# A change to a kernel

A Trainium2 kernel in raw Bass. Each change is traced through the code before it is run; then its result is given, and at the end why.

## The inputs

From the reference program:

~~~python
D_MODEL = 1024
BATCH = 1
SEQ = 256
DEPTH = 1
CHUNK = 64
Q_BLOCK = 128
MIX_WIDTH = D_MODEL
POOL_WIDTH = MIX_WIDTH // 2
POOL_WINDOWS = (2, 4, 8, 16)
POOL_GROUPS = len(POOL_WINDOWS)
POOL_GROUP_DIM = POOL_WIDTH // POOL_GROUPS
ATTN_WIDTH = MIX_WIDTH - POOL_WIDTH
DIFF_HEAD_DIM = 64
V_HEAD_DIM = 2 * DIFF_HEAD_DIM
N_DIFF_HEADS = ATTN_WIDTH // V_HEAD_DIM
IN_WIDTH = POOL_WIDTH + 3 * ATTN_WIDTH
D_FF = 2816
CONV_WIDTH = 3
ROPE_THETA = 10000.0
EPS = 1e-6
D_MIX = 2 * D_MODEL
SSD_WIDTH = D_MIX // 2
SSD_HEAD_DIM = 64
SSD_HEADS = SSD_WIDTH // SSD_HEAD_DIM
SSD_GROUPS = 2
SSD_STATE = 128
SSD_CONV = 4
SSD_XBC = SSD_WIDTH + 2 * SSD_GROUPS * SSD_STATE
ML_WIDTH = D_MIX - SSD_WIDTH
ML_HEADS = 8
ML_HEAD_DIM = ML_WIDTH // ML_HEADS
ML_CONV = 4
IN_COLS = (SSD_WIDTH + SSD_XBC + SSD_HEADS) + (4 * ML_WIDTH + 2 * ML_HEADS)
MOE_GROUPS = 4
EXPERTS_PER_GROUP = 8
N_EXPERTS = MOE_GROUPS * EXPERTS_PER_GROUP
TOP_K = 2
D_EXPERT = D_MODEL // 2
STAB_INIT = -1e30
def setup_inputs(seed=0):
    out = dict(first_inputs(seed))
    for name, value in second_inputs(seed + 1).items():
        if name != "x":
            out[name + "_2"] = value
    return out
def setup_inputs(seed=0):
    import zlib
    import numpy as np
    out = dict(_drawn_inputs(seed))
    spreads = {}
    factors = {'lambda_k2': 4.926,
     'conv_b': 2.695,
     'ml_conv_b_2': 3.43,
     'ml_i_bias_2': 64.0,
     'ml_norm_w_2': 12.517,
     'router_e_b_2': 24.151,
     'norm_f_w_2': 8.023,
     'lambda_q1': 3.803,
     'ssd_conv_b_2': 4.544,
     'ssd_norm_w_2': 4.34,
     'norm2_w_2': 3.085,
     'router_g_b_2': 5.183}
    for name, (base, spread) in spreads.items():
        noise = np.random.default_rng([zlib.crc32(name.encode()), seed]).standard_normal(out[name].shape)
        drawn = base * np.exp(spread * noise) if base else spread * noise
        out[name] = __import__('jax').numpy.asarray(drawn.astype(out[name].dtype))
    for name, factor in factors.items():
        out[name] = (out[name] * factor).astype(out[name].dtype)
    return out
~~~

## The kernel

This version passes the check below. Parts that the changes do not touch are left out, as marked.

~~~python
from contextlib import ExitStack
import numpy as np
import concourse.bass as bass
from concourse import mybir
P = 128
T = 2
S = 256
D = 1024
ALU = mybir.AluOpType
ACT = mybir.ActivationFunctionType
F32 = mybir.dt.float32
F32R = mybir.dt.float32r
# ... lines 13 to 19 left out
HL = 3
PC = 2048
NT = 5
NS = 128 * NT
# ... lines 24 to 61 left out
        for part in range(2):
# ... lines 63 to 88 left out
NSC = 64 ** -0.5
# ... lines 90 to 92 left out
def numbered(names):
    return {n: i + 1 for i, n in enumerate(names)}
COL = numbered([(s, j) for s in ("mix", "attn", "ffn", "n1", "ssd0", "ssd1", "ml0", "ml1")
                for j in range(4 if s in ("mix", "ffn", "n1") else 2)])
P_CUM = numbered(["sums", "turned", "max"])
V_CUM = numbered(["bias", "rows", "max", "nmx"])
# ... lines 99 to 107 stand in the diff
MLS = [4, 5, 4, 5, 4, 5, 4, 4]
MLY = [5, 4, 5, 4, 5, 4, 5, 5]
MIXB = [2, 3, 5, 7]
SPB = {1: 0, 2: 4}
GATB = [7, 0, 1, 2, 3, 4, 5, 6]
# ... lines 113 to 116 left out
X_COLS = numbered([(c, t) for c in range(2) for t in range(T)])
X_ADDS = numbered([(n, t) for n in ("wm0", "wm1", "we0", "we1") for t in range(T)])
FT0 = numbered([("up", g) for g in range(NG)] + [("xbc", c) for c in range(6)]
# ... lines 120 to 138 left out
PI = {n: i for i, n in enumerate(PIECES)}
# ... lines 140 to 166 left out
        self.sem, self.n = sem, 0
    def up(self):
        self.n += 1
        return self.sem
def bc(ap, *shape):
    return ap.broadcast_to(list(shape))
def build(nc, a, out):
    ctx = ExitStack()
    with ctx:
        def sb(name, *shape, dt=F32):
            return ctx.enter_context(nc.sbuf_tensor(name, [P, *shape], dt))
        def sem(name):
            return ctx.enter_context(nc.semaphore("s_" + name))
        raw = [sb(f"raw{i}", PC) for i in range(RAW)]
        WH = [sb(f"WH{i}", PC, dt=F32R) for i in range(HL)]
        WL = [sb(f"WL{i}", PC, dt=F32R) for i in range(HL)]
        HTH, HTL = sb("HTH", 8, S, dt=F32R), sb("HTL", 8, S, dt=F32R)
        MXH, MXL = sb("MXH", 8, S, dt=F32R), sb("MXL", 8, S, dt=F32R)
# ... lines 185 to 188 left out
        X = sb("X", T, D)
        H = sb("H", T, D)
        TMP = sb("TMP", 2, 512)
        CV = sb("CV", 4, S)
# ... lines 193 to 195 left out
        bank = [ctx.enter_context(nc.psum_tensor(f"bank{i}", [P, 512], F32)) for i in range(8)]
# ... lines 197 to 202 left out
        cvf = CV[:, :, :].rearrange("p a b -> p (a b)")
        def const(name, n, at=0):
            return cn[:, CN[name] + at:CN[name] + at + n]
# ... lines 206 to 216 left out
        ss, rs = small(2), small(2)
        posf = small(2)
        lm = small(6)
        mx, nm, sums, rc, cc, esq = small(4), small(8), small(16), small(2), small(2), small(8)
# ... lines 221 to 224 left out
        AV, ADT, LF = small(16), AL[:, :, 0:16], AL[:, :, 16:24]
        gss, grs = small(4), small(4)
        nmt, nmx, den = (small(16).rearrange("p (t h) -> p t h", t=T) for _ in range(3))
        vmean, dsq, va = (small(16).rearrange("p (g t h) -> p g t h", g=2, t=T) for _ in range(3))
# ... lines 229 to 234 stand in the diff
        ang, kk, kc = (XBCT[:, 0, 64 * i:64 * i + 64].rearrange("p (t f) -> p t f", t=T) for i in range(3))
        sin, cos = (XBCT[:, 1, 64 * i:64 * i + 64].rearrange("p (t f) -> p t f", t=T) for i in range(2))
        QKR = ZZ
        RT8 = XS.rearrange("p t (i s) -> p (t i) s", s=S)
# ... lines 239 to 241 left out
        mask = MXH[:, 4:6, :].rearrange("p a b -> p (a b)")
# ... lines 243 to 253 left out
        QKT = big(9216, 8, S)
        DD = [big(384 * i, 384) for i in range(2)]
        ST = [big(768 + 384 * i, 384) for i in range(2)]
        YM = XS
# ... lines 258 to 264 stand in the diff
            n = int(np.prod(shape))
            v = RB[:, rb_at[0]:rb_at[0] + n]
            rb_at[0] += n
# ... lines 268 to 273 stand in the diff
        topq, topi = rb(T, 32), rb(T, 1)
        rb_at[0] -= T * 33
        CR, OI = rb(4, 32), rb(2, 32)
        cnt, Gf = DTv.rearrange("p t c -> p (t c)"), G.rearrange("p t c -> p (t c)")
        t1, lim, pad, top, first = Gf[:, 0:32], Gf[:, 32:37], Gf[:, 37:41], Gf[:, 41:43], Gf[:, 43:44].bitcast(I32)
        FL, US, EQ, TB = rb(32, NT), rb(32 * NT), rb(32 * NT), rb(4)
        MM = el
        rank = CR[:, 2:4, :]
        off, inc = OI[:, 0, :], OI[:, 1, :]
        H2H, H2L = (v[:, :, :].rearrange("p (t a) b -> p t (a b)", t=T) for v in (MXH, MXL))
        def by_row(v):
# ... lines 285 to 290 stand in the diff
        YACC = [big(8 * NS + 512 * NT * i, NT, 512) for i in range(2)]
        GM, EQg = (v.rearrange("p (a b) -> p a b", a=NT) for v in (US, EQ))
        GMf = GM.rearrange("p a b -> p (a b)")
        XCH, XCL = ([v[:, 4 * i:4 * i + 4, :].rearrange("p a (b c) -> p (a b) c", c=128) for i in range(2)]
                    for v in (MXH, MXL))
        XC0 = [HTL[:, 4 * i:4 * i + 4, :].rearrange("p a (b c) -> p (a b) c", c=128) for i in range(2)]
        def xc_of(u):
            return XC0 if u == 0 else (XCH[u % 2], XCL[u % 2])
        hidden = HTH[:, 0:6, :].rearrange("p a b -> p (a b)").rearrange("p (i k c) -> p i k c", i=4, k=3)
        HIH, HIL = ([hidden[:, o + i] for i in range(2)] for o in (0, 2))
        SG = [cvf[:, i * 512:(i + 1) * 512] for i in range(2)]
        GU = [(0, 1), (2, 3)]
# ... lines 303 to 323 left out
        d_cn, d_cn2, d_pt, d_pos, d_br, d_pa, d_pw, d_gb, d_wsm, d_iota, d_wrt, d_gbf, d_out = (
            sem("d_" + n) for n in ("cn", "cn2", "pt", "pos", "br", "pa", "pw", "gb", "wsm", "iota", "wrt", "gbf",
                                    "out"))
        d_raw = [sem(f"d_raw{i}") for i in range(RAW)]
        p_used, p_cols, p_tok0, p_rt, p_score, p_pmean, p_pmix, p_prob, p_av, p_ft0, p_sp, p_spT, p_cb, p_xsT, p_cum = (
            sem("p_" + n) for n in ("used", "cols", "tok0", "rt", "score", "pmean", "pmix", "prob", "av", "ft0", "sp",
                                    "spT", "cb", "xsT", "cum"))
        p_xt, p_seg, p_y, p_mld, p_mls, p_mlT, p_mlv, p_route, p_gat, p_selT, p_hidT, p_back = (
            sem("p_" + n) for n in ("xt", "seg", "y", "mld", "mls", "mlT", "mlv", "route", "gat", "selT", "hidT", "back"))
        a_wh, a_sq, a_h1, a_mask, a_colh, a_rot, a_vcp, a_pcp, a_rtc, a_lam, a_ex, a_atc, a_pmc, a_pmh, a_osq, a_upi, a_sil, \
            a_uph = (sem("a_" + n) for n in ("wh", "sq", "h1", "mask", "colh", "rot", "vcp", "pcp", "rtc", "lam", "ex", "atc",
                                             "pmc", "pmh", "osq", "upi", "sil", "uph"))
# ... lines 336 to 346 stand in the diff
                                                  "gz", "gn", "cum", "mn", "sv", "gh", "xa"))
        v_xtl, v_route, v_sel, v_xst, v_gm, v_xc, v_gs, v_hid, v_hil, v_yg, v_yl, v_xg, v_fo = (
# ... lines 349 to 354 stand in the diff
                if i >= RAW:
                    e.wait_ge(p_used if is_mixed(i - RAW) else v_wl, i - RAW + 1)
                dst = raw[i % RAW][:, :].rearrange("p (k n) -> p k n", k=src.shape[1])
                e.dma_start(dst, src).then_inc(d_raw[i % RAW], 16)
# ... lines 359 to 363 left out
            for t in range(T):
                e.dma_start(X[:, t, :], a["x"][t * P:(t + 1) * P, :]).then_inc(d_x[t], 16)
# ... lines 366 to 385 left out
            e.dma_start(iota, a["iota"].partition_broadcast(P)).then_inc(d_iota, 16)
# ... lines 387 to 411 left out
            e.wait_ge(v_route, V_ROUTE["first"])
            load_unit(0)
            e.wait_ge(v_route, V_ROUTE["units"])
# ... lines 415 to 419 left out
            e.dma_start(out[0:P, :], X[:, 0, :]).then_inc(d_out, 16)
            e.wait_ge(a_fo, 1)
# ... lines 422 to 425 left out
        def scalar(e):
            own = Count(own_a)
            def split(i):
                if i >= HL:
                    e.wait_ge(p_used, i - HL + 1)
                e.wait_ge(d_raw[i % RAW], 16 * (i // RAW + 1))
                n = PC // 2 if is_mixed(i) else PC
                e.activation(WH[i % HL][:, 0:n], raw[i % RAW][:, 0:n], ACT.Copy).then_inc(a_wh, 1)
            def square(name, t, sem_x, x0):
                e.wait_ge(sem_x, x0)
                if SQ[name, t] > 1:
                    e.wait_ge(a_sq, SQ[name, t] - 1)
                e.activation(cvf, X[:, t, :], ACT.Square, accum_out=ss[:, t:t + 1]).then_inc(a_sq, 1)
# ... lines 439 to 444 left out
            def columns(name, gname, k0, banks, dh, part=None):
                for j, w in enumerate(banks):
# ... lines 447 to 449 left out
                    for i in range(2):
                        k = k0 + 2 * j + i
                        e.activation(dh[:, 2 * j + i, :], bank[w][:, i * 256:(i + 1) * 256], ACT.Copy,
                                     scale=ptcol(gname, k)).then_inc(a_colh, 1)
# ... lines 454 to 489 left out
            def soft(h):
                for n in range(2):
# ... lines 492 to 495 left out
                    for i, (c0, c1) in enumerate(HALF_C):
                        s = 4 * h + 2 * n + i
                        e.activation(sx[:, c0:c1], bank[w][:, c0:c1], ACT.Exp, bias=nm[:, m + i:m + i + 1],
                                     scale=NSC, accum_out=sums[:, s:s + 1]).then_inc(a_ex, 1)
# ... lines 500 to 505 left out
            def pool_hi(g):
                e.wait_ge(p_pmix, g + 1)
                e.activation(MXH[:, g, :], bank[MIXB[g]][:, 0:256], ACT.Copy,
                             scale=ptcol("pool_scale", g)).then_inc(a_pmh, 1)
# ... lines 510 to 575 left out
            def conv(kind, c, banks, between=None):
                cw, cb, n = (("ssd_conv_w_2", "ssd_conv_b_2", 12) if kind == "xbc"
                             else ("ml_conv_w_2", "ml_conv_b_2", 16))
                for f in range(2):
# ... lines 580 to 592 left out
                    e.activation(u, bank[banks[f]][:, 0:256], ACT.Identity, bias=ptcol(cb, j),
                                 scale=ptcol(cw, 3 * n + j)).then_inc(a_cvi, 1)
# ... lines 595 to 623 left out
            for t in range(T):
                for b in range(2):
                    e.wait_ge(p_xsT, 2 * t + b + 1)
                    e.activation(XS[:, t, b * 512:(b + 1) * 512], bank[4 + b][:, :], ACT.Copy).then_inc(a_xsc, 1)
            e.wait_ge(p_cb, 2)
            e.wait_ge(d_cn2, 16)
            e.activation(esel, cn[0:48, CN["esel"]:CN["esel"] + 24], ACT.Copy).then_inc(a_cum, 1)
            e.activation(ident_r, ident, ACT.Copy).then_inc(a_cum, 1)
            e.activation(neg_r, const("neg", 384), ACT.Copy).then_inc(a_cum, 1)
            e.wait_ge(p_cum, P_CUM["turned"])
            e.activation(rowsT, bank[1][0:48, 0:256], ACT.Copy).then_inc(a_cum, 1)
            z_job(1)
            def gated_squares(g):
                for t in range(T):
# ... lines 638 to 641 left out
                    e.activation(cvf[:, t * 512:(t + 1) * 512], XS[:, t, g * 512:(g + 1) * 512], ACT.Square,
                                 accum_out=gss[:, k:k + 1]).then_inc(a_gsq, 1)
            fill = [(n, kh) for n in ("v0", "v1", "o0", "o1") for kh in range(2)]
            for pair, (n, kh) in enumerate(fill):
# ... lines 646 to 650 left out
                for t in range(T if kh else 0):
                    evac(n, t, PI[n, 1])
                    if n[0] == "v":
                        for i in range(4):
                            m = e.activation(VV[:, t, (4 * c + i) * 128:(4 * c + i + 1) * 128],
                                             bank[6 + t][:, i * 128:(i + 1) * 128], ACT.Copy,
                                             accum_out=vmean[:, c, t, i:i + 1])
                        m.then_inc(a_vv, 1)
                    else:
                        e.activation(OG[:, t, c * 512:(c + 1) * 512], bank[6 + t][:, :], ACT.Copy).then_inc(a_og, 1)
# ... lines 661 to 674 left out
            def ml_turned(h):
# ... lines 676 to 678 left out
                e.activation(ST[h % 2], bank[MLY[h]][:, 0:384], ACT.Copy).then_inc(a_stc, 1)
            def value_squares(g):
                e.wait_ge(p_mlv, 4 * g + 4)
                for t in range(T):
                    e.activation(TMP[:, t, :], bank[2 * t + g][:, :], ACT.Square).then_inc(a_csq, 1)
# ... lines 684 to 687 left out
            for h in range(8):
# ... lines 689 to 697 left out
                elif h == 3:
                    e.wait_ge(a_og, 4)
                    e.activation(OG, OG, ACT.Tanh, scale=0.5).then_inc(a_ogt, 1)
                elif h == 4:
                    value_squares(0)
                elif h == 6:
                    columns("ml0", "ml_norm_w_2", 0, (0, 2), HTH[:, 0:4, :])
            value_squares(1)
            split(PI["wm1", 0] + 2)
            split(PI["wm1", 1] + 2)
            split(PI["we", 0, 0] + 2)
            columns("ml1", "ml_norm_w_2", 4, (0, 2), HTH[:, 4:8, :])
            split(PI["we", 1, 0] + 2)
            e.wait_ge(g_wr, 8)
            e.activation(wsh[:, 0:288], wr_norm, ACT.Copy).then_inc(a_whs, 1)
            def x_columns(c, t):
                k = X_COLS[c, t]
# ... lines 715 to 733 stand in the diff
            e.activation(dm, dm, ACT.Exp).then_inc(a_route, 1)
            split(NP)
            split(NP + 1)
            def gathered(k, half):
                e.wait_ge(p_gat, 8 * half + k + 1)
                e.activation(XST[k // 4][:, k % 4, half * (NS // 2):(half + 1) * (NS // 2)], bank[GATB[k]][:, 0:NS // 2],
                             ACT.Copy, scale=ptcol("norm2_by_row", k)).then_inc(a_xst, 1)
            for k in range(8):
                gathered(k, 0)
            e.wait_ge(a_xst, 8)
            for i in range(2):
                e.activation(XC0[0][:, 4 * i:4 * i + 4, :], XST[i][:, :, 0:128], ACT.Copy).then_inc(a_xch, 1)
# ... lines 746 to 748 left out
            e.wait_ge(v_route, V_ROUTE["units"])
            count = e.value_load(TBI[0:1, 3:4], min_val=0, max_val=UNITS)
            tile = {}
            def load_tile(u):
                tile[u] = e.value_load(TBI[u:u + 1, 1:2], min_val=0, max_val=NT - 1)
            def features(u):
                for i in range(2):
# ... lines 756 to 768 stand in the diff
                n = min(4, 2 * NT - 4 * j)
                e.wait_ge(p_selT, j + 1)
                e.activation(SELT[:, 2 * j:2 * j + n // 2, :].rearrange("p a b -> p (a b)"),
                             bank[SELB[j]][:, 0:128 * n], ACT.Copy).then_inc(a_selT, 1)
            def turn_hidden(u):
                e.wait_ge(p_hidT, u + 1)
# ... lines 775 to 787 stand in the diff
                    split(i + 1)
                turn_hidden(u - 1)
                split(i + 2)
                split(i + 3)
# ... lines 792 to 798 stand in the diff
                i = unit_base(u + 1)
                split(i)
                turn_hidden(u)
                split(i + 1)
                e.activation(sel_last.unsqueeze(1), SELT[:, bass.ds(tile[u], 1), :], ACT.Copy).then_inc(a_selL, 1)
                e.wait_ge(v_yg, 2 * u)
                for n, (j, hf) in enumerate(EARLY):
                    e.activation(back_parts(u, n)[0], YACC[hf][:, j, :], ACT.Copy).then_inc(a_yh, 1)
                e.wait_ge(p_used, i + 2)
                for n, (j, hf) in enumerate(LATE, 8):
                    y = YACC[hf][:, j, :] if j < NT else bank[GU[(u + 1) % 2][hf]][:, :]
                    e.activation(back_parts(u, n)[0], y, ACT.Copy).then_inc(a_yh, 1)
# ... lines 811 to 823 left out
            e.activation(cvf, X[:, 0, :], ACT.Square, accum_out=ss[:, 0:1]).then_inc(a_sq, 1)
            for hf in range(2):
                e.wait_ge(v_xadd, 11 + hf)
                e.activation(SG[hf], X[:, 1, hf * 512:(hf + 1) * 512], ACT.Square,
                             accum_out=(ss, rs)[hf][:, 1:2]).then_inc(a_sq, 1)
            e.wait_ge(v_xg, 2)
            e.wait_ge(g_rstd, RSTD["out", 1])
            e.activation(TMP[:, 0, :], TMP[:, 0, :], ACT.Copy, scale=rs[:, 1:2]).then_inc(a_fo, 1)
        def vector(e):
            own = Count(own_v)
            def split(i):
# ... lines 835 to 837 left out
                e.tensor_tensor(l, r, h.bitcast(F32), ALU.subtract).then_inc(v_wl, 1)
            def mean_eps(dst, src, n):
                return e.tensor_scalar(dst, src, 1.0 / n, EPS, ALU.mult, ALU.add)
            def means(name):
                for t in range(T):
                    e.wait_ge(a_sq, SQ[name, t])
                    mean_eps(rs[:, t:t + 1], ss[:, t:t + 1], D).then_inc(v_ms, 1)
            def row0(name):
                means(name)
                e.wait_ge(g_rstd, RSTD[name, 0])
                e.tensor_scalar(H[:, 0, :], X[:, 0, :], rs[:, 0:1], None, ALU.mult).then_inc(v_h0, 1)
            def columns(name, gname, k0, banks, dh, dl, part=None):
                for j, w in enumerate(banks):
# ... lines 851 to 858 left out
                    m.then_inc(v_coll, 1)
            def evac(name, t, piece):
                if t == 0:
                    e.wait_ge(p_tok0, TOK0[name])
                else:
                    e.wait_ge(p_used, piece + 1)
# ... lines 865 to 871 left out
            e.tensor_tensor(WL[0][:, 0:PC // 2], raw[0][:, 0:PC // 2], WH[0][:, 0:PC // 2].bitcast(F32),
                            ALU.subtract).then_inc(v_w0, 1)
            e.wait_ge(a_wh, 1)
            e.tensor_tensor(WL[0][:, PC // 2:PC], raw[0][:, PC // 2:PC], WH[0][:, PC // 2:PC].bitcast(F32),
                            ALU.subtract).then_inc(v_wl, 1)
# ... lines 877 to 909 left out
            def rope(c, t):
# ... lines 911 to 1149 left out
            for pair in range(8):
# ... lines 1151 to 1163 left out
                if pair == 1:
# ... lines 1165 to 1168 left out
                    e.tensor_tensor(nmt, nmx, CS[:, :, 16:24], ALU.subtract).then_inc(v_cum, 1)
# ... lines 1170 to 1187 left out
            def x_add(name, t, w, c, piece):
                xv = X[:, t, c * 512:(c + 1) * 512]
                evac(name, t, piece)
                e.tensor_tensor(xv, bank[w][:, :], xv, ALU.add).then_inc(v_xa, 1)
            def head_scales(g):
# ... lines 1193 to 1212 left out
                e.scalar_tensor_tensor(out=va[:, g], in0=va[:, g], scalar=4.0 / 128, in1=dsq[:, g], op0=ALU.mult,
                                       op1=ALU.add).then_inc(v_ms, 1)
            def scale_heads(g):
                e.wait_ge(g_rstd, RSTD[f"ml{g}"])
                for t in range(T):
                    yv = heads4(YM, t, g)
                    e.tensor_tensor(yv, yv, bc(va[:, g, t, :].unsqueeze(2), P, 4, 128), ALU.mult).then_inc(v_gh, 1)
# ... lines 1220 to 1238 left out
            split(PI["wm1", 1] + 2)
            scale_heads(1)
            for t in range(T):
                x_add("wm1", t, 6 + t, 1, PI["wm1", 1])
            split(PI["we", 0, 0] + 2)
            columns("ml1", "ml_norm_w_2", 4, (0, 2), HTH[:, 4:8, :], HTL[:, 4:8, :])
            split(PI["we", 1, 0] + 2)
            e.wait_ge(a_whs, 2)
            e.tensor_tensor(wsl[:, 0:288], wr_norm, wsh[:, 0:288].bitcast(F32), ALU.subtract).then_inc(v_wsl, 1)
            def x_columns(c, t):
                e.wait_ge(a_xth, X_COLS[c, t])
                h, l = (v[:, :, t * 128:(t + 1) * 128] for v in xcols[c])
# ... lines 1251 to 1268 stand in the diff
                e.scalar_tensor_tensor(out=L[:, t, :], in0=bank[5][:, t * 64:t * 64 + 36], scalar=rs[:, t:t + 1],
                                       in1=brow("router_g_b_2", 36), op0=ALU.mult, op1=ALU.add).then_inc(own.up(), 1)
            def bt(v, n):
# ... lines 1272 to 1278 stand in the diff
                after()
                e.tensor_tensor(eq, vals, bt(mval, n), ALU.is_ge).then_inc(own.up(), 1)
                after()
                e.scalar_tensor_tensor(out=eq, in0=eq, scalar=-100.0, in1=bc(iot.unsqueeze(1), P, T, n),
                                       op0=ALU.mult, op1=ALU.add).then_inc(own.up(), 1)
# ... lines 1284 to 1299 stand in the diff
                                   op1=ALU.add).then_inc(own.up(), 1)
            top1(el, 32, const("iota", 32, 4), m2_, oh2)
# ... lines 1302 to 1312 stand in the diff
            e.tensor_tensor(cnt, CR[:, 0, :], CR[:, 1, :], ALU.add).then_inc(own.up(), 1)
            after()
            e.scalar_tensor_tensor(out=t1, in0=cnt, scalar=0.0, in1=const("desc", 32), op0=ALU.is_gt,
                                   op1=ALU.mult).then_inc(own.up(), 1)
# ... lines 1317 to 1321 left out
            e.tensor_scalar(first, top[:, 0:1], -1.0, 32.0, ALU.mult, ALU.add).then_inc(v_route, 1)
            e.tensor_tensor(off, inc, cnt, ALU.subtract).then_inc(own.up(), 1)
# ... lines 1324 to 1336 left out
            e.scalar_tensor_tensor(out=pad, in0=lim[:, 0:NT - 1], scalar=128.0, in1=lim[:, 1:NT], op0=ALU.add,
                                   op1=ALU.subtract).then_inc(own.up(), 1)
# ... lines 1339 to 1343 left out
            e.tensor_tensor(shift, shift, bc(pad.unsqueeze(1), P, 32, NT - 1), ALU.mult).then_inc(own.up(), 1)
# ... lines 1345 to 1349 left out
            e.tensor_tensor(rank, rank, bc(off.unsqueeze(1), P, T, 32), ALU.add).then_inc(own.up(), 1)
            for ohx, px in ((oh1, pos), (oh2, pos2)):
                after()
                e.tensor_tensor(MM, ohx, rank, ALU.mult).then_inc(own.up(), 1)
                after()
                e.reduce_sum(px, MM, AX).then_inc(own.up(), 1)
            e.wait_ge(d_iota, 16)
            for half in range(2):
                hs = slice(half * (NS // 2), (half + 1) * (NS // 2))
                for t in range(T):
                    after()
                    e.tensor_scalar(SEL[:, t, hs], iota[:, hs], pos[:, t:t + 1], None, ALU.is_equal).then_inc(own.up(), 1)
                for t in range(T):
# ... lines 1363 to 1369 stand in the diff
            FLf = FL.rearrange("p a b -> p (a b)")
            EQ4 = EQ.rearrange("p (a b) -> p a b", a=32)
            e.tensor_tensor(FL, o4, lo, ALU.max).then_inc(own.up(), 1)
            e.wait_ge(own.sem, own.n - 1)
            e.tensor_tensor(EQ4, i4, hi, ALU.min).then_inc(own.up(), 1)
            after()
            e.tensor_tensor(FL, EQ4, FL, ALU.is_gt).then_inc(own.up(), 1)
            after()
            e.tensor_tensor_scan(US, bc(ones[:, 0:1], P, 32 * NT), FLf, 0.0, ALU.mult, ALU.add).then_inc(own.up(), 1)
            after()
            e.scalar_tensor_tensor(out=EQ, in0=US, scalar=const("up1", 1), in1=FLf, op0=ALU.is_equal,
                                   op1=ALU.mult).then_inc(own.up(), 1)
            e.tensor_copy(TB[:, 3:4], US[:, 32 * NT - 1:32 * NT]).then_inc(own.up(), 1)
            for i, code_name in enumerate(("ecode", "tcode")):
                after()
                e.tensor_tensor(FLf, EQ, const(code_name, 32 * NT), ALU.mult).then_inc(own.up(), 1)
# ... lines 1386 to 1391 left out
            e.tensor_copy(TBI, TB).then_inc(v_route, 1)
            split(NP)
            e.wait_ge(a_xch, 2)
# ... lines 1395 to 1398 left out
            def gathered(k):
                e.wait_ge(p_gat, 8 + k + 1)
                e.tensor_scalar(XST[k // 4][:, k % 4, NS // 2:NS], bank[GATB[k]][:, 0:NS // 2], ptcol("norm2_by_row", k),
# ... lines 1402 to 1407 left out
            e.wait_ge(a_route, A_ROUTE["dm"])
            e.reduce_sum(gsum, ge2, AX).then_inc(own.up(), 1)
            e.tensor_scalar(g1, dm, 1.0, None, ALU.add).then_inc(own.up(), 1)
            after()
            e.tensor_tensor(g1, g1, gsum, ALU.mult).then_inc(own.up(), 1)
# ... lines 1413 to 1424 stand in the diff
            sl = bc(const("slot", NT).unsqueeze(2), P, NT, 32)
# ... lines 1426 to 1433 stand in the diff
            e.tensor_tensor(GM, GM, EQg, ALU.mult).then_inc(own.up(), 1)
            after()
            e.wait_ge(v_route, V_ROUTE["units"])
# ... lines 1437 to 1441 left out
            def gate_column(u):
                e.tensor_copy(gs[u % 2], GMf[:, bass.ds(code[u], 1)]).then_inc(v_gs, 1)
            def gate_hidden(u):
                e.wait_ge(p_used, unit_base(u) + 4)
                e.wait_ge(a_sg, u + 1)
# ... lines 1447 to 1449 left out
            def features_low(u):
                e.wait_ge(a_xch, 2 * u + 2)
# ... lines 1452 to 1468 left out
            def gather_y(u):
                for hf in range(2):
# ... lines 1471 to 1473 left out
                    e.tensor_tensor(yv, bank[YB[hf]][:, :].unsqueeze(1), yv, ALU.add).then_inc(v_yg, 1)
            def turn_hidden(u):
                e.wait_ge(a_tmpc, u + 1)
                if u > 1:
                    e.wait_ge(p_used, unit_base(u))
                e.tensor_tensor(HIL[u % 2], bank[TBK][:, 0:384].rearrange("p (k c) -> p k c", k=3),
                                HIH[u % 2].bitcast(F32), ALU.subtract).then_inc(v_hil, 1)
            def unit(u):
# ... lines 1482 to 1492 left out
                if u > 1:
                    e.wait_ge(p_used, unit_base(u - 1) + 6)
# ... lines 1495 to 1500 left out
            def last_unit(u):
# ... lines 1502 to 1504 left out
                e.wait_ge(p_used, unit_base(u) + 6)
                gather_y(u - 1)
                split(i + 1)
                for n, (j, hf) in enumerate(EARLY):
                    h, l = back_parts(u, n)
                    e.wait_ge(a_yh, n + 1)
                    e.tensor_tensor(l, YACC[hf][:, j, :], h.bitcast(F32), ALU.subtract).then_inc(v_yl, 1)
                for n, (j, hf) in enumerate(LATE, 8):
                    y = YACC[hf][:, j, :] if j < NT else bank[GU[(u + 1) % 2][hf]][:, :]
                    h, l = back_parts(u, n)
                    e.wait_ge(a_yh, n + 1)
                    e.tensor_tensor(l, y, h.bitcast(F32), ALU.subtract).then_inc(v_yl, 1)
# ... lines 1517 to 1595 left out
        def tensor(e):
# ... lines 1597 to 1600 left out
            def warm(n, w):
                for _ in range(n):
                    e.matmul(bank[w][:, 0:128], ident, ident, start=True, stop=True)
# ... lines 1604 to 1627 left out
            def tok_half(lh, ll, i, kh, banks, free=(), tok0=False, cols=None, ready=None, between=None):
                wh, wl = piece(i, 4)
# ... lines 1630 to 1646 left out
            def feature_tiles(i, banks, c, free, half, between=None, cols=None):
                wh, wl = piece(i, 8)
# ... lines 1649 to 1756 left out
            for g in range(NG + 1):
# ... lines 1758 to 1763 left out
                if g:
                    wh, wl = piece(PI["down", g - 1], 2)
                    for f in range(2):
                        j, s = 2 * (g - 1) + f, 2 * ((g - 1) % 2) + f
                        e.wait_ge(v_mxl, j + 1)
                        for t in range(T):
                            for hf in range(2):
                                ts, hs = slice(t * 128, (t + 1) * 128), slice(hf * 512, (hf + 1) * 512)
# ... lines 1772 to 1917 left out
            e.wait_ge(v_coll, COL["ssd1", 1])
            for h in range(8):
# ... lines 1920 to 1922 left out
                else:
                    k = CVT["mk", 3, 0]
                    tok_half(MXH, MXL, PI["wm0", h - 6], h - 6, (6, 7), () if h > 6 else ((v_cvt, k), (v_cvt, k + 1)),
# ... lines 1926 to 1929 left out
            tok_half(MXH, MXL, PI["wm1", 0], 0, (6, 7), ((v_xa, 1), (v_xa, 2)), between=lambda: ml_v(7))
            tok_half(MXH, MXL, PI["wm1", 1], 1, (6, 7), tok0=True)
            e.wait_ge(v_coll, COL["ml0", 1])
            tok_half(HTH, HTL, PI["we", 0, 0], 0, (4, 5), ((v_sv, 8), (a_stc, 8)))
            tok_half(HTH, HTL, PI["we", 1, 0], 0, (6, 7), ((v_xa, 3), (v_xa, 4)))
            columns(YM[:, :, 512:1024], (0, 2), ((v_gh, 3), (v_gh, 4)), ((v_coll, COL["ml0", 0]), (v_coll, COL["ml0", 1])))
            e.wait_ge(v_coll, COL["ml1", 1])
# ... lines 1937 to 1957 stand in the diff
            bw, MMf = bank[6], MM.rearrange("p t e -> p (t e)")
# ... lines 1959 to 1984 stand in the diff
                e.wait_ge(a_xst, 12)
                e.wait_ge(v_gm, 1)
                for j in range(3):
                    w, n = SELB[j], min(4, 2 * NT - 4 * j)
                    for i in range(n):
                        tau, t = 2 * j + i // 2, i % 2
                        m = e.transpose(bank[w][:, i * 128:(i + 1) * 128],
                                        SEL[:, t, tau * 128:(tau + 1) * 128].bitcast(F32), ident)
                    m.then_inc(p_selT, 1)
            def turn_hidden(u):
# ... lines 1995 to 1997 left out
                for k in range(4):
                    m = e.transpose(bank[TBK][:, k * 128:(k + 1) * 128], SG[u % 2][:, k:512:4], ident)
                m.then_inc(p_hidT, 1)
            def down(u, i, banks=YB):
                e.wait_ge(v_hil, u + 1)
                for k in range(3):
                    if k % 2 == 0:
                        wh, wl = piece(i + k // 2, 2)
                    for hf in range(2):
                        hs = slice(hf * 512, (hf + 1) * 512)
                        if k == 0 and banks == YB:
                            e.wait_ge(*((v_yg, 2 * u - 1 + hf) if u else (a_selT, 3)))
                        m = three(bank[banks[hf]][:, :], HIH[u % 2][:, k, :], HIL[u % 2][:, k, :], wh[:, k % 2, hs],
                                  wl[:, k % 2, hs], k == 0, False)
                    if k == 1:
                        m.then_inc(p_used, 1)
# ... lines 2014 to 2017 left out
                m.then_inc(p_used, 1)
            def unit(u):
# ... lines 2020 to 2024 left out
                for b in range(2):
                    if u > 1 and b == 0:
                        e.wait_ge(a_sg, u - 1)
# ... lines 2028 to 2031 left out
                    elif u == 0:
                        gate_matrix()
                        e.wait_ge(a_xst, 10)
                    for kh in range(2):
                        wh, wl = piece(i, 4)
# ... lines 2037 to 2039 left out
                        m.then_inc(p_used, 1)
# ... lines 2041 to 2045 left out
            e.wait_ge(v_route, V_ROUTE["units"])
# ... lines 2047 to 2055 left out
            def last_unit(u):
# ... lines 2057 to 2059 left out
                e.wait_ge(a_selL, 1)
# ... lines 2061 to 2117 left out
~~~

## The check

Each version is built for the chip and then run in the instruction-level simulator with its race detector on. The run must end, and the outputs must be finite and agree with the reference within bounds. A version can fail by a data race, a semaphore race, a deadlock, NaN or inf, wrong values, a read of memory that it has not written, or a refusal by the build. The simulator fills memory that was never written with NaN and refuses most reads of bytes that still belong to an earlier tile. The race detector takes semaphore waits and drains, with what follows from them, as order. Queue order serves between TensorE's matmuls and transposes, except in the row-tile case below; on another engine it does not order a compute instruction's write after an earlier compute instruction's read, whatever the distance. It also counts as data races, when nothing orders them, two engines on one PSUM bank and 32-partition quadrant, reads included; two matmuls from different row tiles of one tiling mode into one bank and quadrant; and two Pool instructions in which different Q7 cores both read or both write the same 16 partitions, the cores being counted from each operand's start partition. A wait on an engine's compute instruction covers its earlier compute instructions. Most reads of SBUF or PSUM bytes last written under another tensor's name are refused, padding included.

## Change 1, to the kernel above

~~~diff
--- before.py
+++ after.py
@@ -99,9 +99,10 @@
 A_CUM = numbered(["sel", "ident", "neg", "rows"])
 RSTD = numbered([(s, t) for s in ("mix", "attn", "ffn", "fin", "n1") for t in range(T)]
                 + ["ssd0", "ssd1", "ml0", "ml1"] + [(s, t) for s in ("n2", "out") for t in range(T)])
-SQ = numbered([(s, t) for s in ("mix", "ffn", "fin", "n1", "n2") for t in range(T)] + [("out", i) for i in range(3)])
-V_ROUTE = numbered(["ge2", "mm", "dm", "h2l", "first", "units", "gates"])
-A_ROUTE = numbered(["h2h", "ge2", "dm"])
+SQ = numbered([(s, t) for s in ("mix", "ffn", "fin", "n1") for t in range(T)]
+              + [("n2", c, t) for c in range(2) for t in range(T)] + [("out", i) for i in range(3)])
+V_ROUTE = numbered(["ge2", "mm", "dm", "first", "units", "gates"])
+A_ROUTE = numbered(["ge2", "dm"])
 P_ROUTE = numbered(["counts", "gates"])
 HROW = numbered(["ffn", "n1"])
 TOK0 = numbered(["q", "k", "v", "p", "z0", "z1", "v0", "v1", "o0", "o1", "wm0", "wm1", "we0", "we1"])
@@ -229,6 +230,7 @@
         TBI = small(4).bitcast(I32)
         gs = [small(1) for _ in range(2)]
         IG = G[:, :, 16:24]
+        ssh, rsu, rsS = gss[:, 0:2], [grs[:, i:i + 1] for i in range(2)], vmean.rearrange("p g t h -> p (g t h)")[:, 0:NT]
         ZZ, XBCT, XS, VV = big(0, T, D), big(2048, 12, S), big(5120, T, D), big(7168, T, D)
         pool_a = BIG[:, 9216:10752]
         pool_w = BIG[:, 10752:11264].rearrange("p (g c) -> p g c", g=4)
@@ -258,7 +260,8 @@
         gbf = H[:, 0, :]
         iota = big(10240, NS)
         wr_raw, wr_norm = big(4096, 288), big(4384, 288)
-        xcols = [[v[:, o:o + 4, :] for v in vs] for vs, o in (((MXH, MXL), 4), ((HTH, HTL), 0))]
+        xcols = [[v[PI["we", 1, 0] % HL][:, 0:4 * S].rearrange("p (k s) -> p k s", k=4) for v in (WH, WL)],
+                 [v[:, 0:4, :] for v in (HTH, HTL)]]
         RB = H[:, 1, :]
         rb_at = [0]
         def rb(*shape):
@@ -268,6 +271,7 @@
             assert rb_at[0] <= 1024
             return v.rearrange("p (a b) -> p a b", a=shape[0]) if len(shape) == 2 else v
         L = rb(T, 36)
+        GX = L.rearrange("p t c -> p (t c)")[:, 0:33 * T].rearrange("p (t c) -> p t c", t=T)
         goh, ge2 = rb(T, 4), rb(T, 4)
         oh1, oh2, el = rb(T, 32), rb(T, 32), rb(T, 32)
         gmx, gsum, m1_, m2_, dm, g1, g2, pos, pos2 = (rb(2) for _ in range(9))
@@ -285,6 +289,9 @@
             return v.rearrange("q (p k) -> q k p", k=8)
         def in_rows(v):
             return v.rearrange("q (k p) -> q k p", k=8)
+        def row_halves(v, t, c):
+            ps = slice(c * 64, (c + 1) * 64)
+            return by_row(X[:, t, :])[:, :, ps], in_rows(v[:, t, :])[:, :, ps]
         SEL = HTH[:, 0:NT, :].rearrange("p a b -> p (a b)").rearrange("p (t s) -> p t s", t=T)
         SELT = HTL[:, 0:NT, :]
         XST = [big(4 * NS * i, 4, NS) for i in range(2)]
@@ -336,11 +343,11 @@
         a_cvi, a_cvs, a_cth, a_whs, a_sptv, a_ln, a_aexp, a_zs, a_xsc, a_sege, a_vv, a_og, a_gsq, a_emx, a_stc, a_ogt, \
             a_nexp, a_csq, a_cum = (sem("a_" + n) for n in ("cvi", "cvs", "cth", "whs", "sptv", "ln", "aexp", "zs", "xsc",
                                                      "sege", "vv", "og", "gsq", "emx", "stc", "ogt", "nexp", "csq", "cum"))
-        a_xth, a_route, a_xst, a_selT, a_xch, a_sg, a_hih, a_tmpc, a_yh, a_selL, a_fo = (
-            sem("a_" + n) for n in ("xth", "route", "xst", "selT", "xch", "sg", "hih", "tmpc", "yh", "selL", "fo"))
-        v_wl, v_ms, v_h0, v_coll, v_ang, v_ropm, v_rope, v_lam, v_nm, v_rec, v_sm, v_pml, v_ors, v_on, \
+        a_xth, a_route, a_xst, a_selT, a_xch, a_sg, a_tmpc, a_yh, a_selL, a_fo = (
+            sem("a_" + n) for n in ("xth", "route", "xst", "selT", "xch", "sg", "tmpc", "yh", "selL", "fo"))
+        v_wl, v_ms, v_h0, v_coll, v_ang, v_ropm, v_rope, v_lam, v_nm, v_sm, v_pml, v_ors, v_on, \
             v_xadd, v_upg, v_upt, v_upm, v_mxl, v_fx = (
-                sem("v_" + n) for n in ("wl", "ms", "h0", "coll", "ang", "ropm", "rope", "lam", "nm", "rec",
+                sem("v_" + n) for n in ("wl", "ms", "h0", "coll", "ang", "ropm", "rope", "lam", "nm",
                                         "sm", "pml", "ors", "on", "xadd", "upg", "upt", "upm", "mxl", "fx"))
         v_cvt, v_qk, v_wsl, v_gv, v_lem, v_lf, v_adt, v_cbv, v_xd, v_ww, v_gz, v_gn, v_cum, v_mn, v_sv, \
             v_gh, v_xa = (sem("v_" + n) for n in ("cvt", "qk", "wsl", "gv", "lem", "lf", "adt", "cbv", "xd", "ww",
@@ -349,6 +356,7 @@
             sem("v_" + n) for n in ("xtl", "route", "sel", "xst", "gm", "xc", "gs", "hid", "hil", "yg", "yl", "xg", "fo"))
         g_rstd, g_xsd, g_vm, g_vc, g_wr, g_yz = (sem("g_" + n) for n in ("rstd", "xsd", "vm", "vc", "wr", "yz"))
         own_v, own_a = (sem("own_" + n) for n in "va")
+        a_rh, v_rl, a_rsu = sem("a_rh"), sem("v_rl"), sem("a_rsu")
         a_w0, v_w0 = sem("a_w0"), sem("v_w0")
         def sync(e):
             def load_piece(i, src):
@@ -715,19 +723,28 @@
                 e.wait_ge(p_xt, k)
                 e.activation(xcols[c][0][:, :, t * 128:(t + 1) * 128],
                              bank[2 * c + t][:, :].rearrange("p (k s) -> p k s", k=4), ACT.Copy).then_inc(a_xth, 1)
+            def half_squares(c, t):
+                e.wait_ge(v_xa, X_ADDS[f"we{c}", t])
+                e.wait_ge(a_sq, SQ["n2", c, t] - 1)
+                e.activation(cvf[:, 0:512], X[:, t, c * 512:(c + 1) * 512], ACT.Square,
+                             accum_out=(ssh, ss)[c][:, t:t + 1]).then_inc(a_sq, 1)
+            def rows_high(c, t):
+                x, h = row_halves(H2H, t, c)
+                e.activation(h, x, ACT.Copy).then_inc(a_rh, 1)
+            e.wait_ge(p_used, PI["wm1", 1] + 1)
+            for t in range(T):
+                half_squares(0, t)
+                rows_high(0, t)
             x_columns(0, 0)
             x_columns(0, 1)
-            for t in range(T):
-                x_columns(1, t)
-                e.wait_ge(v_xa, X_ADDS["we1", t])
-                e.wait_ge(a_sq, SQ["n2", t] - 1)
-                e.activation(cvf, X[:, t, :], ACT.Square, accum_out=ss[:, t:t + 1]).then_inc(a_sq, 1)
+            half_squares(1, 0)
+            x_columns(1, 0)
+            x_columns(1, 1)
+            half_squares(1, 1)
+            rows_high(1, 0)
+            rows_high(1, 1)
             e.wait_ge(p_sp, 2)
             e.activation(TMP[0:36, 1, 0:256], bank[4][0:36, 0:256], ACT.Copy).then_inc(a_sptv, 1)
-            for t in range(T):
-                e.wait_ge(g_rstd, RSTD["n2", t])
-                m = e.activation(in_rows(H2H[:, t, :]), by_row(X[:, t, :]), ACT.Copy, scale=rs[:, t:t + 1])
-            m.then_inc(a_route, 1)
             e.wait_ge(v_route, V_ROUTE["ge2"])
             e.activation(ge2, ge2, ACT.Exp).then_inc(a_route, 1)
             e.wait_ge(v_route, V_ROUTE["dm"])
@@ -756,13 +773,17 @@
                     xs4 = XST[i].rearrange("p k (t c) -> p k t c", t=NT)
                     e.activation(XCH[u % 2][:, 4 * i:4 * i + 4, :].unsqueeze(2), xs4[:, :, bass.ds(tile[u], 1), :],
                                  ACT.Copy).then_inc(a_xch, 1)
+            def norm_column(u):
+                e.activation(rsu[u % 2], rsS[:, bass.ds(tile[u], 1)], ACT.Copy).then_inc(a_rsu, 1)
             load_tile(1)
             e.wait_ge(v_xst, 4)
             e.wait_ge(a_xst, 12)
             features(1)
             split(NP + 3)
             e.wait_ge(p_used, NP + 2)
-            e.activation(SG[0], bank[GU[0][0]][:, :], ACT.Silu).then_inc(a_sg, 1)
+            e.wait_ge(v_gm, 2)
+            e.activation(SG[0], bank[GU[0][0]][:, :], ACT.Silu, scale=rsS[:, 0:1]).then_inc(a_sg, 1)
+            norm_column(1)
             split(NP + 4)
             split(NP + 5)
             for j in range(3):
@@ -775,13 +796,14 @@
                 if u > 1:
                     e.wait_ge(p_used, unit_base(u))
                 e.activation(HIH[u % 2], bank[TBK][:, 0:384].rearrange("p (k c) -> p k c", k=3),
-                             ACT.Copy).then_inc(a_hih, 1)
+                             ACT.Copy)
                 e.activation(TMP[:, u % 2, 0:128], bank[TBK][:, 384:512], ACT.Copy).then_inc(a_tmpc, 1)
             def unit(u):
                 if u > 1:
                     load_tile(u)
                     e.wait_ge(p_used, unit_base(u - 2) + 4)
                     features(u)
+                    norm_column(u)
                 i = unit_base(u)
                 if u > 1:
                     split(i)
@@ -792,7 +814,8 @@
                 e.wait_ge(p_used, i + 2)
                 if u > 1:
                     e.wait_ge(p_hidT, u - 1)
-                e.activation(SG[u % 2], bank[GU[u % 2][0]][:, :], ACT.Silu).then_inc(a_sg, 1)
+                e.wait_ge(a_rsu, u)
+                e.activation(SG[u % 2], bank[GU[u % 2][0]][:, :], ACT.Silu, scale=rsu[u % 2]).then_inc(a_sg, 1)
                 split(i + 4)
                 split(i + 5)
             def last_unit(u):
@@ -1251,18 +1274,26 @@
                 e.tensor_tensor(l, bank[2 * c + t][:, :].rearrange("p (k s) -> p k s", k=4), h.bitcast(F32),
                                 ALU.subtract).then_inc(v_xtl, 1)
             def row_mean(t):
-                e.wait_ge(a_sq, SQ["n2", t])
+                e.wait_ge(a_sq, SQ["n2", 1, t])
+                e.tensor_tensor(ss[:, t:t + 1], ss[:, t:t + 1], ssh[:, t:t + 1], ALU.add).then_inc(own.up(), 1)
+                e.wait_ge(own.sem, own.n)
                 mean_eps(rs[:, t:t + 1], ss[:, t:t + 1], D).then_inc(v_ms, 1)
+            def rows_low(c, t):
+                e.wait_ge(a_rh, 2 * c + t + 1)
+                (x, h), (_, l) = row_halves(H2H, t, c), row_halves(H2L, t, c)
+                e.tensor_tensor(l, x, h.bitcast(F32), ALU.subtract).then_inc(v_rl, 1)
             for t in range(T):
                 x_add("we0", t, 4 + t, 0, PI["we", 0, 1])
+                rows_low(0, t)
             for t in range(T):
                 x_columns(0, t)
             x_add("we1", 0, 6, 1, PI["we", 1, 1])
+            x_add("we1", 1, 7, 1, PI["we", 1, 1])
             x_columns(1, 0)
-            x_add("we1", 1, 7, 1, PI["we", 1, 1])
             row_mean(0)
             x_columns(1, 1)
             row_mean(1)
+            rows_low(1, 0)
             e.wait_ge(p_spT, 2)
             for t in range(T):
                 e.wait_ge(g_rstd, RSTD["n2", t])
@@ -1272,7 +1303,7 @@
                 return bc(v.unsqueeze(2), P, T, n)
             def after():
                 e.wait_ge(own.sem, own.n)
-            def top1(vals, n, iot, mval, onehot):
+            def first_largest(vals, n, iot, mval):
                 eq, idx = (topq, topi) if n == 32 else (topq[:, :, 0:n], topi)
                 after()
                 e.reduce_max(mval, vals, AX).then_inc(own.up(), 1)
@@ -1284,16 +1315,20 @@
                 after()
                 e.tensor_reduce(idx[:, :, 0], eq, AX, ALU.min).then_inc(own.up(), 1)
                 after()
+                return eq, idx
+            def top1(vals, n, iot, mval, onehot):
+                eq, idx = first_largest(vals, n, iot, mval)
                 e.tensor_tensor(onehot, eq, bt(idx[:, :, 0], n), ALU.is_equal).then_inc(own.up(), 1)
-            top1(L[:, :, 0:4], 4, const("iota", 4), gmx, goh)
-            e.tensor_tensor(ge2, L[:, :, 0:4], bt(gmx, 4), ALU.subtract).then_inc(v_route, 1)
-            after()
-            e.tensor_scalar(goh, goh, 1.0, 1e30, ALU.subtract, ALU.mult).then_inc(own.up(), 1)
-            after()
-            for t in range(T):
+            eq, idx = first_largest(L[:, :, 0:4], 4, const("iota", 4), gmx)
+            for t in range(T):
+                e.tensor_scalar(goh[:, t, :], eq[:, t, :], idx[:, t, :], -1e30, ALU.subtract,
+                                ALU.mult).then_inc(own.up(), 1)
+            for t in range(T):
+                e.wait_ge(own.sem, own.n - 1)
                 e.tensor_tensor(el[:, t, :].rearrange("p (g c) -> p g c", g=4),
                                 L[:, t, 4:36].rearrange("p (g c) -> p g c", g=4),
                                 bc(goh[:, t, :].unsqueeze(2), P, 4, 8), ALU.add).then_inc(own.up(), 1)
+            e.tensor_tensor(ge2, L[:, :, 0:4], bt(gmx, 4), ALU.subtract).then_inc(v_route, 1)
             top1(el, 32, const("iota", 32, 4), m1_, oh1)
             after()
             e.scalar_tensor_tensor(out=el, in0=oh1, scalar=-2e30, in1=el, op0=ALU.mult,
@@ -1302,11 +1337,7 @@
             after()
             e.tensor_tensor(MM, oh1, oh2, ALU.add).then_inc(v_route, 1)
             e.tensor_tensor(dm, m2_, m1_, ALU.subtract).then_inc(v_route, 1)
-            e.wait_ge(a_route, A_ROUTE["h2h"])
-            for t in range(T):
-                m = e.scalar_tensor_tensor(out=in_rows(H2L[:, t, :]), in0=by_row(X[:, t, :]), scalar=rs[:, t:t + 1],
-                                           in1=in_rows(H2H[:, t, :].bitcast(F32)), op0=ALU.mult, op1=ALU.subtract)
-            m.then_inc(v_route, 1)
+            rows_low(1, 1)
             e.wait_ge(p_route, P_ROUTE["counts"])
             e.tensor_copy(CR, bank[6][:, 0:128].rearrange("p (a b) -> p a b", a=4)).then_inc(own.up(), 1)
             after()
@@ -1363,7 +1394,10 @@
                     e.wait_ge(own.sem, own.n - 1 + t)
                     m = e.scalar_tensor_tensor(out=SEL[:, t, hs], in0=iota[:, hs], scalar=pos2[:, t:t + 1],
                                                in1=SEL[:, t, hs].bitcast(F32), op0=ALU.is_equal, op1=ALU.add)
-                m.then_inc(v_sel, 1)
+                    if half == 0:
+                        m.then_inc(v_sel, 1)
+                if half:
+                    m.then_inc(v_sel, 1)
             e.tensor_tensor(inc, off, cnt, ALU.add).then_inc(own.up(), 1)
             o4, i4 = (bc(v.unsqueeze(2), P, 32, NT) for v in (off, inc))
             lo, hi = (bc(const(n, NT).unsqueeze(1), P, 32, NT) for n in ("lo", "hi"))
@@ -1413,12 +1447,15 @@
             after()
             e.reciprocal(g1, g1).then_inc(own.up(), 1)
             after()
+            e.tensor_tensor(g1, g1, rs, ALU.mult).then_inc(own.up(), 1)
+            e.tensor_copy(GX[:, :, 32:33], rs.unsqueeze(2)).then_inc(own.up(), 1)
+            e.wait_ge(own.sem, own.n - 1)
             e.tensor_tensor(g2, g1, dm, ALU.mult).then_inc(own.up(), 1)
             e.tensor_tensor(oh1, oh1, bt(g1, 32), ALU.mult).then_inc(own.up(), 1)
             e.wait_ge(own.sem, own.n - 1)
             e.tensor_tensor(oh2, oh2, bt(g2, 32), ALU.mult).then_inc(own.up(), 1)
             after()
-            e.tensor_tensor(oh1, oh1, oh2, ALU.add).then_inc(v_route, 1)
+            e.tensor_tensor(GX[:, :, 0:32], oh1, oh2, ALU.add).then_inc(v_route, 1)
             split(NP + 2)
             split(NP + 3)
             og, ig = (bc(v.unsqueeze(1), P, NT, 32) for v in (off, inc))
@@ -1426,8 +1463,9 @@
             e.tensor_tensor(EQg, og, sl, ALU.is_le).then_inc(own.up(), 1)
             after()
             e.wait_ge(p_route, P_ROUTE["gates"])
-            e.tensor_tensor(GM, bank[6][:, 0:32 * NT].rearrange("p (a b) -> p a b", a=NT), EQg,
-                            ALU.mult).then_inc(v_gm, 1)
+            bg = bank[6][:, 0:33 * NT].rearrange("p (a b) -> p a b", a=NT)
+            e.tensor_tensor(GM, bg[:, :, 0:32], EQg, ALU.mult).then_inc(v_gm, 1)
+            e.tensor_copy(rsS, bg[:, :, 32]).then_inc(v_gm, 1)
             e.wait_ge(v_gm, 1)
             e.tensor_tensor(EQg, ig, sl, ALU.is_gt).then_inc(own.up(), 1)
             after()
@@ -1937,21 +1975,23 @@
             def turn_x(c, t):
                 e.wait_ge(v_xa, X_ADDS[f"we{c}", t])
                 transpose4(2 * c + t, X[:, t, c * 512:(c + 1) * 512]).then_inc(p_xt, 1)
-            def logits(c):
+            def logits(c, end):
                 wh, wl = (v[:, 0:288].rearrange("p (k n) -> p k n", k=8) for v in (wsh, wsl))
                 xh, xl = xcols[c]
                 e.wait_ge(v_wsl, 2)
                 e.wait_ge(v_xtl, X_COLS[c, 1])
-                for i in range(4):
+                for i in range(end - 2 if c == 0 else 0, end):
                     m = three(bank[4][0:36, 0:256], wh[:, 4 * c + i, :], wl[:, 4 * c + i, :], xh[:, i, :], xl[:, i, :],
                               c == 0 and i == 0, c == 1 and i == 3)
                 return m
             tok_half(HTH, HTL, PI["we", 0, 1], 1, (4, 5), tok0=True)
             tok_half(HTH, HTL, PI["we", 1, 1], 1, (6, 7), tok0=True, between=lambda: [turn_x(0, t) for t in range(T)])
             turn_x(1, 0)
-            logits(0)
+            logits(0, 2)
             turn_x(1, 1)
-            logits(1).then_inc(p_sp, 1)
+            logits(0, 4)
+            warm(2, 0)
+            logits(1, 4).then_inc(p_sp, 1)
             small_turn(36, 2)
             warm(20, 0)
             e.wait_ge(v_route, V_ROUTE["mm"])
@@ -1959,26 +1999,30 @@
             e.matmul(bw[:, 0:64], ones, MMf, start=True, stop=True)
             e.matmul(bw[:, 64:128], tri, MMf, start=True, stop=True).then_inc(p_route, 1)
             warm(36, 0)
-            for half in range(2):
-                e.wait_ge(v_sel, half + 1)
-                hs = slice(half * (NS // 2), (half + 1) * (NS // 2))
+            e.wait_ge(v_rl, 4)
+            for t in range(T):
+                e.wait_ge(v_sel, t + 1)
                 for k in range(8):
-                    if half == 0 and k == 0:
-                        e.wait_ge(v_route, V_ROUTE["h2l"])
-                    if half:
-                        e.wait_ge(a_xst, k + 1)
-                    for t in range(T):
-                        for i, part in enumerate((H2H, H2L)):
-                            m = e.matmul(bank[GATB[k]][:, 0:NS // 2], part[:, t, k * 128:(k + 1) * 128], SEL[:, t, hs],
-                                         start=(t == 0 and i == 0), stop=(t == 1 and i == 1))
-                    m.then_inc(p_gat, 1)
+                    for i, part in enumerate((H2H, H2L)):
+                        m = e.matmul(bank[GATB[k]][:, 0:NS // 2], part[:, t, k * 128:(k + 1) * 128],
+                                     SEL[:, t, 0:NS // 2], start=(t == 0 and i == 0), stop=(t == 1 and i == 1))
+                    if t:
+                        m.then_inc(p_gat, 1)
+            e.wait_ge(v_sel, 3)
+            for k in range(8):
+                e.wait_ge(a_xst, k + 1)
+                for t in range(T):
+                    for i, part in enumerate((H2H, H2L)):
+                        m = e.matmul(bank[GATB[k]][:, 0:NS // 2], part[:, t, k * 128:(k + 1) * 128],
+                                     SEL[:, t, NS // 2:NS], start=(t == 0 and i == 0), stop=(t == 1 and i == 1))
+                m.then_inc(p_gat, 1)
             def gate_matrix():
                 e.wait_ge(v_route, V_ROUTE["gates"])
                 e.wait_ge(v_xst, 4)
-                bg = bank[6][:, 0:32 * NT].rearrange("p (a b) -> p a b", a=NT)
+                bg = bank[6][:, 0:33 * NT].rearrange("p (a b) -> p a b", a=NT)
                 for j in range(NT):
                     for t in range(T):
-                        m = e.matmul(bg[:, j, :], SEL[:, t, j * 128:(j + 1) * 128].bitcast(F32), oh1[:, t, :],
+                        m = e.matmul(bg[:, j, :], SEL[:, t, j * 128:(j + 1) * 128].bitcast(F32), GX[:, t, :],
                                      start=(t == 0), stop=(t == 1))
                 m.then_inc(p_route, 1)
             def turn_selection():
~~~

### Trace

1. The hunks in order.
 - Tables: SQ gives n2 four entries; V_ROUTE loses "h2l"; A_ROUTE loses "h2h".
 - Views: `ssh` on gss, `rsu` on grs, `rsS` on vmean; xcols[0] moves from MXH/MXL to a WH/WL slot; GX lies on L; `row_halves`.
 - Semaphores: a_hih and v_rec go; a_rh, v_rl, a_rsu arrive.
 - Scalar: half squares, `rows_high`, the scaled Silu, `norm_column`.
 - Vector: row_mean adds halves; `rows_low`; a new group choice; v_sel counts to 3; rs is folded into g1 and GX; rsS is copied from bank 6, raising v_gm to 2.
 - Tensor: logits in parts, `warm(2, 0)`, the gather's first half by t, a gate matrix 33 columns wide.

2. Does xcols[0] overwrite live weights? Pieces are used in the order we00, we10, we01, we11, then NP, and the four splits from `PI["wm1", 0] + 2` to `PI["we", 1, 0] + 2` agree, so we10 is NP-3 and NP shares its slot. x_columns(0, t) waits p_xt, from a transpose issued inside tok_half of we11, after we10's matmuls. Split(NP) on Scalar follows `e.wait_ge(p_sp, 2)`, after the last logits; Vector's follows p_spT. 4*S = 1024 columns fit in 2048. Closed.

3. Is MXH free for rows_high? `e.wait_ge(p_used, PI["wm1", 1] + 1)` follows the last MXH/MXL matmul. rows_high(0, t) reads X columns c*512 to c*512+511 (column = 8p+k, p from 64c), after v_xa for we0,t. rows_low waits a_rh = 2c+t+1, giving 1, 2, 3, 4 in the order issued. That wait also orders Vector's own write of X before its read, since a_rh follows v_xa.

4. Squares: SQ n2 runs (0,0), (0,1), (1,0), (1,1), the issue order, so each `SQ["n2", c, t] - 1` orders the rewrite of cvf. row_mean(t) waits the second half, adds, waits its own increment and raises v_ms once, as before.

5. Is there a cycle? Vector: x_add we0,0; rows_low(0,0); we0,1; rows_low(0,1); columns; we1,0; we1,1. Scalar's rows_high(0,0) needs only v_xa for we0,0. Tensor's turn_x(1,1) follows logits(0, 2), which needs v_xtl 2, met earlier. None is found. `warm(2, 0)` writes bank 0 after the v_xtl 2 wait, hence after both reads of it.

6. Group choice: eq is iota-100 at maxima and iota elsewhere; eq-idx is 0 at the choice, at least 1 for a tie and about 100 for the rest. Times -1e30 that is at most -1e30 outside the group, down to about -1e32, finite. A rival tie at -1e30 exceeds the -2e30 given to the first expert, but the group's seven others rank above both. The waits `own.n - 1` meet goh0, then goh1.

7. Gather: v_sel is 1 and 2 in half 0 and 3 after half 1, matching `t + 1` and 3. Eight groups open at t=0 lie in eight banks, each with one start, so no group clears another's bits. v_rl 4 covers H2L and, through a_rh, H2H.

8. Values: the gather is now unscaled. Silu takes scale rs, and g1*rs puts rs on the up product through the gate. Empty slots get rs 0 and gate 0. GX is written over L after ge2's read, ordered through a_route "dm". Column 32 precedes the increment of "gates".

9. rsu: norm_column(3) rewrites rsu[1], read by Silu(1). Scalar's turn_hidden(1) in unit(2) waits p_hidT 2, whose transposes read gated SG[1], after a_sg 2. Ordered. a_hih is gone, but the shown waiter in Vector's turn_hidden uses a_tmpc, raised later on the same engine.

10. Bank 6 has a new reader. Vector now does `e.tensor_tensor(GM, bg[:, :, 0:32], ...).then_inc(v_gm, 1)`, then `e.tensor_copy(rsS, bg[:, :, 32]).then_inc(v_gm, 1)`. The copy reads PSUM bank 6 and finishes at v_gm 2. Who writes bank 6 next? turn_selection holds `e.wait_ge(a_xst, 12)`, then the unchanged `e.wait_ge(v_gm, 1)`, then transposes into bank[SELB[j]] for j = 0, 1, 2. SELB's definition is left out. Its v_gm wait guards a bank GM read: SEL is not written by GM, and GM reads no PSUM but bank 6. So the printed wait indicates that SELB holds 6.

11. Does another wait cover the copy? a_xst 12 comes from Scalar's gathered evacuations, which do not wait on v_gm. Pieces NP to NP+3 need splits issued before the copy on both engines. Scalar does wait v_gm 2 before Silu(0), but its later products that Tensor takes (a_sg 1, split NP+4, split NP+5) are first needed by unit 1, likely after the transposes. An order through turn_hidden(0) would need that call before turn_selection; the call site is left out, yet unit 0's end, before any hidden turn, is the natural place. So v_gm 1 lets Tensor write while the copy still reads.

12. The Trainium skill's PSUM page says a TensorE write and a VectorE read in one bank and quadrant at once is a collision, different bytes included. A wait on the first Vector instruction does not cover the second.

13. Weighing: the other hunks close, with finite and consistent values. The one open place is the second bank 6 read behind a wait that still counts one increment. The forecast is a data race between the rsS copy and the selection transposes, subject to the unseen SELB and call site.

Verdict before the run: it fails with a data race (chance of passing: 30 in 100).

### Result

The version failed with a data race.

~~~text
PsumBankConflict: PSUM bank conflict (core 0): PE WRITE(bank6) and the earlier DVE READ(bank6) both use PSUM bank 6, partitions 0-31, and nothing orders them: the earlier instruction is DVE instruction #727 and engine PE is only synchronized with DVE instructions through #726.
Prior Instruction I-7075 : DVE TensorCopy out=[dt.float32@sm_set+350:[[416, 128], [1, 5]]] in=[dt.float32@bank6_set+32:[[512, 128], [33, 5]]]  update:S[s_v_gm]++1
Current Instruction I-15527 :  PE Matmult out=[dt.float32@bank6_set:[[512, 128], [1, 128]]] in=[dt.float32@cn_set:[[1748, 128], [1, 128]], dt.float32@HTH_set+512:[[2048, 128], [1, 128]]] start_tensor_calc=True stop_tensor_calc=True is_transpose=True tile_size=(128, 128) tile_position=(0, 0) 
~~~

## Trying a fix

Steps 10 and 11 found it: DVE instruction #727 is the `rsS` copy raising `v_gm` to 2, #726 the `GM` product; the PE transpose waits only for count 1 before writing `bank6`. The wait in `turn_selection` must count both; Vector's own `v_gm` wait guards only `EQg`.

~~~diff
--- before.py
+++ after.py
@@ -2028,5 +2028,5 @@
             def turn_selection():
                 e.wait_ge(a_xst, 12)
-                e.wait_ge(v_gm, 1)
+                e.wait_ge(v_gm, 2)
                 for j in range(3):
                     w, n = SELB[j], min(4, 2 * NT - 4 * j)
~~~

Count 2 is raised by the copy itself, so every selection transpose follows both reads of bank 6. The copy needs only the gate matrix that Tensor issued earlier, and nothing from the transposes, so no cycle arises. Scalar's wait before the first Silu already uses 2. The remaining risk is a second fault in later, partly unseen unit code, such as `rsu` reuse or the removed `a_hih`; passing is likelier than not. Chance of passing: 82 in 100.

The patched version passed the check.

The pass confirms that counting the copy closes the fault in the simulator; the patched version was not run on a chip. This cures it, keeps every line of the change, and gives up only the transposes' overlap with the copy. The forecast's "needs only the gate matrix" is false: Vector reaches the copy after `split(NP + 2)` and `split(NP + 3)`. The old wait for 1 had the same needs, since the `GM` product also stands after both splits. The call site of `turn_selection` is left out, but it must come after the gate matrix: `v_gm` rises only after `gate_matrix` has raised `p_route`, so the wait placed before it on Tensor would never end.

## Why change 1 failed

The rule, from the check and the Trainium skill's PSUM page, is that a Tensor write and a Vector read of one bank and quadrant need an order, even for different columns. Before the change, the gate product was the only read of that bank shown between the gate matrix and the transposes, so a wait for 1 sufficed. On a chip an overlap can raise PSUM_COLLISION and give wrong read data.

The trace in hindsight. Steps 10 to 12 decided it. Step 10 inferred that SELB contains 6, and step 11 guessed the call site of `turn_selection`; both concern left-out lines. The message confirms the first and the missing order, though it does not show the call site. Its operand `HTH_set+512`, which is SEL at t = 0 and tau = 4, also gives the group, j = 2, which the trace did not work out. Step 5's "needs only" is false: `rows_high(0, 0)` also stands behind the `p_used` wait that step 3 names and the `a_sq` wait in `half_squares`, though neither closes a cycle. The pass of the patched version supports the closing of the other hunks in the simulator, without testing any of them alone.

To carry over. When a change adds a second read of a PSUM bank behind a counted semaphore, check that every later access by another engine to the same bank and quadrant is ordered after the new read. A wait for the new count gives that order; a wait for the count of the earlier read alone does not.
